# A change to a kernel

A Trainium2 kernel in raw Bass. Each change is traced through the code before it is run; then its result is given, and at the end why.

## The inputs

From the reference program:

~~~python
D_MODEL = 1024
BATCH = 1
SEQ = 512
DEPTH = 2
GRID_W = 64
CTX_LEN = 256
EPS = 1e-6
ADA_CHUNKS = 6
MLA_HEADS = 4
MLA_NOPE = 64
MLA_ROPE = 32
MLA_QK = MLA_NOPE + MLA_ROPE
MLA_V = 64
MLA_Q_LORA = 192
MLA_KV_LORA = 128
ROPE_THETA = 10000.0
Q_BLOCK = 128
GDN_HEADS = 4
GDN_DK = 128
GDN_DV = 128
GDN_CONV = 3
GDN_CHUNK = 64
POOL_WINDOWS = (2, 4, 8, 16)
POOL_GROUP = 64
POOL_WIDTH = POOL_GROUP * len(POOL_WINDOWS)
D_MIX = MLA_HEADS * MLA_V + GDN_HEADS * GDN_DV + POOL_WIDTH
N_EXPERTS = 16
EC_CAPACITY_FACTOR = 2
D_EXPERT = 512
IN_SPLITS = (MLA_Q_LORA, MLA_KV_LORA, MLA_ROPE,
             GDN_HEADS * GDN_DK, GDN_HEADS * GDN_DK, GDN_HEADS * GDN_DV, GDN_HEADS * GDN_DV,
             2 * GDN_HEADS, 2 * GDN_HEADS, POOL_WIDTH)
IN_COLS = sum(IN_SPLITS)
kernel_name = "hybrid_mla_gdn_pool_ecmoe_dit"
~~~

The reference program's inputs, by name, type and shape:

~~~text
x: float32 [1, 512, 1024]
c: float32 [1, 1024]
ctx: float32 [1, 256, 1024]
c_ctx: float32 [1024]
ada_w: float32 [2, 1024, 6144]
ada_b: float32 [2, 6144]
norm1_g: float32 [2, 1024]
norm2_g: float32 [2, 1024]
w_in: float32 [2, 1024, 2672]
mla_q_a_norm: float32 [2, 192]
mla_w_uq: float32 [2, 192, 384]
mla_kv_a_norm: float32 [2, 128]
mla_w_ukv: float32 [2, 128, 512]
mla_q_norm: float32 [2, 96]
mla_k_norm: float32 [2, 96]
gdn_conv_w: float32 [2, 3, 1536]
gdn_a_log: float32 [2, 2, 4]
gdn_dt_bias: float32 [2, 2, 4]
gdn_norm_g: float32 [2, 128]
pool_w: float32 [2, 4, 64, 64]
pool_scale: float32 [2, 256]
w_out: float32 [2, 1024, 1024]
moe_router: float32 [2, 1024, 16]
moe_w_gate: float32 [2, 16, 1024, 512]
moe_w_up: float32 [2, 16, 1024, 512]
moe_w_down: float32 [2, 16, 512, 1024]
~~~

## The kernel

This version passes the check below. Parts that the changes do not touch are left out, as marked.

~~~python
from contextlib import ExitStack
import numpy as np
import concourse.bass as bass
from concourse import mybir
F32 = mybir.dt.float32
ALU = mybir.AluOpType
ACT = mybir.ActivationFunctionType
AX = mybir.AxisListType
P = 128
D = 1024
KD = D // P
CTX = 256
SEQ = 512
T = CTX + SEQ
NT = T // P
CT = CTX // P
# ... lines 17 to 25 left out
WINDOWS = (2, 4, 8, 16)
PG = 64
PAD = 8
N_EXP = 16
F_EXP = 512
FK = F_EXP // P
# ... lines 32 to 38 stand in the diff
FROM = 4
HALF = P // 2
LENT = 4
FIRST_CHUNK = 8
SPARE = (2, 3)
# ... lines 44 to 62 left out
OFF = [int(x) for x in np.cumsum((0,) + SPLITS)]
# ... lines 64 to 67 left out
SLOT_COLS = 256
BANKS = 8
KAB = ROPE + 16
SEGS = ((0, CTX), (CTX, SEQ))
COL_ADA, COL_N1, COL_N2, COL_CONV, COL_KV, COL_GN, COL_Q, COL_PS = 0, 48, 56, 64, 100, 101, 102, 104
N_COLS = 106
IN_LOADS = [("pool", OFF[9], OFF[10]), ("qlkv", 0, SLOT_COLS), ("kvr", SLOT_COLS, OFF[3])]
IN_LOADS += [("qkv%d" % j, OFF[3] + 256 * j, OFF[3] + 256 * (j + 1)) for j in range(6)]
IN_LOADS += [("z%d" % j, OFF[6] + 256 * j, OFF[6] + 256 * (j + 1)) for j in range(2)]
def shape_constants():
    s = np.arange(P)
    out = {"k_ident": np.eye(P, dtype=np.float32)}
    out["k_tri"] = np.stack([s[:, None] <= s[None, :], s[:, None] >= s[None, :]], 1).astype(np.float32)
    lev = np.zeros((P, 2, 4, HALF), np.float32)
    half = HALF * (s // HALF)[:, None] + np.arange(HALF)[None, :]
# ... lines 83 to 87 left out
        lev[:, 1, n - FROM] = same & low_row & ~low_col
    lev[:, :, 2] = (s[:, None] == half)[:, None, :]
    lev[:, 0, 3] = s[:, None] // BLOCK == half // BLOCK
    lev[:, 1, 3] = (s[:, None] // BLOCK) % 2 == (half // BLOCK) % 2
    out["k_lev"] = lev
# ... lines 93 to 99 stand in the diff
    ar = (t // GRID_W).astype(np.float32)[:, None] * inv
    ac = (t % GRID_W).astype(np.float32)[:, None] * inv
    cos = np.concatenate([np.cos(ar), np.cos(ar), np.cos(ac), np.cos(ac)], 1)
    sin = np.concatenate([-np.sin(ar), np.sin(ar), -np.sin(ac), np.sin(ac)], 1)
    tab = np.stack([cos, sin], 1).astype(np.float32)
    out["k_rope"] = np.ascontiguousarray(tab.reshape(SEQ // P, P, 2, ROPE).transpose(1, 0, 2, 3))
    pool = np.zeros((P, 2, 17), np.float32)
    for g, w in enumerate(WINDOWS):
        rows, c = slice(64 * (g % 2), 64 * (g % 2) + 64), g // 2
# ... lines 109 to 114 left out
def build_program(nc, A, out):
    ctx = ExitStack()
    with ctx:
        def sb(name, shape):
            return ctx.enter_context(nc.sbuf_tensor(name, shape, F32))
        def sem(name):
            return ctx.enter_context(nc.semaphore(name))
        xT = sb("xT", [P, KD, T])
        hT = sb("hT", [P, KD, T])
        ring = sb("ring", [P, SLOTS, KD * SLOT_COLS])
        big = sb("big", [P, 12 * T])
        sz = sb("sz", [P, 4 * T])
        dT = sb("dT", [P, 2, T])
        arena = sb("arena", [P, 12 * T])
        ident = sb("ident", [P, P])
        ones = sb("ones", [P, P])
        tri = sb("tri", [P, 2, P])
# ... lines 132 to 140 stand in the diff
        cstage = arena[0:16, 11 * T:11 * T + P]
        cols = sb("cols", [P, N_COLS])
        scol = sb("scol", [P, 2 * KD + 30])
        modraw = sb("modraw", [P, DEPTH * 6 * KD, 2])
        amods = sb("amods", [P, DEPTH, 2, KD, 2])
        mlaw = sb("mlaw", [P, 2 * H * QK + H * (NOPE + DV)])
        wuq = mlaw[:, 0:2 * H * QK].rearrange("p (k c) -> p k c", k=2)
        wukv = mlaw[:, 2 * H * QK:]
        poolw = sb("poolw", [P, 2, P])
        router = sb("router", [P, KD, N_EXP])
        rown = sb("rown", [P, 2, QK])
        gpar = sb("gpar", [P, 2, 8])
        eps = sb("eps", [P, 3])
        small = sb("small", [P, 628])
        psum = ctx.enter_context(nc.psum_tensor("psum", [P, BANKS, 512], F32))
# ... lines 156 to 158 left out
        def at(t, first, shape):
            n = int(np.prod(shape))
# ... lines 161 to 181 left out
        assert 3 * H * QK + 2 * H * ROPE <= 2 * T
        kabrow = arena[64:64 + KAB, 0:T]
        rparts = dT[:, :, :].rearrange("p c t -> p (c t)")[:, 2 * SLOT_COLS:2 * SLOT_COLS + T]
        wr = at(arena, 9 * GH * P, (2, KD, 32))
        UO = (PAD, CTX + 3 * PAD)
# ... lines 187 to 218 left out
        gA = at(dT[:, :, :].rearrange("p c t -> p (c t)"), 2 * SLOT_COLS, (2, 2 * GH, HALF))
# ... lines 220 to 236 left out
        arow = dT[:, :, :].rearrange("p c t -> p (c t)")[:, 0:2 * SLOT_COLS].rearrange("p (a c) -> p a c", a=2)
        ada_rounds = ((0, 2 * KD, 32), (1, 0, 32), (1, 32, 8))
        ada_stage = [at(mlaw, 2 * G1, (2, P)), at(mlaw, 2 * G1, (2, P)),
                     dT[:, :, :].rearrange("p c t -> p (c t)")[:, 2 * T - 2 * P:2 * T].rearrange("p (c m) -> p c m", c=2)]
        hrow = at(big, 0, (NT, D))
        n_slot = KD * SLOT_COLS
        Sl = at(arena, 7 * T + n_slot, (SEQ,))
        Sc = at(arena, 7 * T + n_slot + SEQ, (CTX,))
        tokrow = at(arena, 7 * T + n_slot + SEQ + CTX, (SEQ,))
        hflat = hT[:, :, :].rearrange("p k t -> p (k t)")
        places = [
            [at(big, NT * D, (KD, SLOT_COLS)), at(arena, 7 * T, (KD, SLOT_COLS)), at(sz, 0, (2, D)),
             at(hflat, 0, (2, D)), at(hflat, n_slot, (2, D)), at(hflat, 2 * n_slot, (2, D))],
            [at(big, NT * D, (KD, SLOT_COLS)), xT[:, :, 0:CTX], at(sz, 0, (2, D)), at(arena, 7 * T, (2, D)),
             at(big, CT * D, (2, D)), at(big, CT * D + n_slot, (2, D))]]
        wide_places = [[at(big, NT * D, (KD // 2, 2 * SLOT_COLS)), at(arena, 7 * T, (KD // 2, 2 * SLOT_COLS))],
                       [at(big, NT * D, (KD // 2, 2 * SLOT_COLS)), None]]
        assert CTX == SLOT_COLS and NT * D + n_slot <= 12 * T
        xlat = at(big, 0, (D,))
# ... lines 256 to 262 stand in the diff
        hid = at(arena, 1536 + 2 * HW, (2, HW))
        hidT = at(arena, 1536 + 4 * HW, (2, HW))
        ylat = at(arena, 1536 + 6 * HW, (D,))
        yctx = at(arena, 1536 + 6 * HW + D, (D // 2,))
        gcol = small[:, 0:32].rearrange("p (i w) -> p i w", w=4)
        gnow = small[:, 32:36]
        gb = small[:, 0:96].rearrange("p (w i c) -> p w i c", w=2, i=NT)
        gc = small[:, 96:144].rearrange("p (d i h) -> p d i h", d=2, i=NT)
        beta = small[:, 144:192].rearrange("p (d i h) -> p d i h", d=2, i=NT)
        gc_beta = small[:, 96:192]
        lane_g = small[:, 192:240].rearrange("p (s r) -> p s r", s=3)
        lane_b = small[:, 240:288].rearrange("p (s r) -> p s r", s=3)
        krp = small[:, 436:628].rearrange("p (i c) -> p i c", i=NT)
        rs12 = small[:, 384:396].rearrange("p (i w) -> p i w", w=2)
        ss4 = small[:, 396:404].rearrange("p (n h) -> p n h", n=2)
        nm = small[:, 408:410]
        sm = small[:, 352:360].rearrange("p (n h) -> p n h", n=2)
        rden = small[:, 416:420].rearrange("p (c h) -> p c h", c=2)
        grow = small[0:4 * NT * GH, 468:468 + P]
        gt4 = small[:, 436:468].rearrange("p (q d w h) -> p q d w h", q=2, d=2, w=2)
        aff = small[:, 436:532].rearrange("p (i e) -> p i e", i=NT)
        rt6 = small[:, 368:374]
        rstd6 = small[:, 374:380]
        rbias = small[:, 380:380 + 2 * N_EXP].rearrange("p (c e) -> p c e", c=2)
        mrow = dT[0:4 * KD, :, :].rearrange("p c t -> p (c t)")[:, 0:P]
        modp = small[:, 596:628].rearrange("p (w c k) -> p w c k", w=2, c=2)
# ... lines 289 to 299 stand in the diff
        kkD = [nc.dram_tensor("key_blocks_%d" % l, (NT * GH, P, BLOCK), F32).ap() for l in range(DEPTH)]
        xD = [nc.dram_tensor("inverse_blocks_%d" % l, (2, NT, GH, P, BLOCK), F32).ap() for l in range(DEPTH)]
        modD = [nc.dram_tensor("channel_mods_%d" % l, (2, 2, D), F32).ap() for l in range(DEPTH)]
        hD = [nc.dram_tensor("h_rows_%s" % n, (SEGS[g][1], D), F32).ap() for g, n in enumerate(("ctx", "lat"))]
        slot_full = [sem("slot_full%d" % i) for i in range(SLOTS)]
# ... lines 305 to 315 left out
        NAMES = ["zero", "pcol", "par", "mods1", "mods2", "rinv", "sq1", "sqd1", "hx1", "h1", "sqp1", "sq2", "sqd2", "upad", "pool", "sqm",
                 "abw", "abraw", "abexp", "abln", "gbd", "row1", "rowr", "rowa", "row2", "nm", "rden", "cv1", "qkv", "lsq",
                 "lmul", "osum", "dex", "eb", "dm", "x0", "xd", "away", "ml", "qg", "osq", "mixd", "rmax",
                 "rexp", "aff", "top", "hrow", "att", "tok", "idx", "gath", "sdec", "grow", "gr0", "gr1", "cur", "scat", "arow", "adaw0", "adaw1", "S", "dve", "pool_e",
                 "modw", "modr", "pairs", "lanes", "ldiff", "lexp", "xout", "xin"]
        FIRST_ALONE = ("zero", "scat", "arow", "adaw0", "adaw1")
        LANES = ("pairs", "lanes", "ldiff", "lexp", "xout", "xin")
        COUNT_ON = ("sq1", "sqd1", "hx1", "h1", "sqp1", "sq2", "sqd2", "modw", "modr") + LANES
# ... lines 324 to 348 left out
        def product_ready(eng, key, i=None):
            b, n, per = where[key]
            eng.wait_ge(bank_full[b], plus(n + 1, per, i))
            return psum[:, b, :]
        def read_out(ins, key):
            ins.then_inc(bank_free[where[key][0]], 1)
        def evacuated(eng, key, i=None):
            b, n, per = where[key]
            eng.wait_ge(bank_free[b], plus(n + 1, per, i))
# ... lines 358 to 366 left out
        def row_jobs(l):
# ... lines 368 to 370 left out
            assert len(units) == len(jobs)
# ... lines 372 to 395 left out
        def channel_parameters(eng, l):
            for dst, src in (
# ... lines 398 to 407 left out
                eng.dma_start(dst, src).then_inc(sems[l]["pcol"], 16)
        block = ctx.enter_context(nc.Block())
        @block.tensor
        def _(pe):
# ... lines 412 to 430 left out
            def claim(key):
                while turn[0] % BANKS in held:
                    turn[0] += 1
                b = turn[0] % BANKS
                turn[0] += 1
                bank_unused(b)
                second_of.pop(b, None)
                where[key] = (b, uses[b], 0)
                uses[b] += 1
                return psum[:, b, :]
            def done(ins, key):
                ins.then_inc(bank_full[where[key][0]], 1)
# ... lines 443 to 504 left out
            def ada_turn(n):
# ... lines 506 to 509 left out
                rows_ = slice(0, 4 * count)
# ... lines 511 to 541 left out
            for l in range(DEPTH):
# ... lines 543 to 961 left out
                def out_part(n, ks):
# ... lines 963 to 968 left out
                    for k in ks:
                        if k in OUT_GDN:
                            pe.wait_ge(s["mixd"], k - OUT_GDN[0] + 1)
                        for g, b in out_b[n]:
                            t0, x = SEGS[g]
# ... lines 974 to 991 left out
                def router_bias():
                    b = claim(("rb", l))
                    for c in range(2 if need_ctx else 1):
                        for k in range(KD):
                            m = pe.matmul(b[:, c * N_EXP:(c + 1) * N_EXP], lhsT=mods_of[l][:, 3 * KD + k, c:c + 1].to_broadcast(
                                [P, P]), rhs=router[:, k, :], start=k == 0, stop=k == KD - 1)
                    done(pe.transpose(b[0:4 * KD, P:2 * P], modp.rearrange("p w c k -> p (w c k)"), ident[:, :]), ("rb", l))
                def router_part(ks):
                    for k in ks:
                        r = 32 * (k % 4)
                        for g, b in rp:
                            evacuated(pe, ("y", l, k, g))
                            t0, n = SEGS[g]
# ... lines 1005 to 1031 left out
                for i in tiles:
                    m = pe.matmul(b[:, i * N_EXP:(i + 1) * N_EXP], lhsT=rparts[:, i * P:(i + 1) * P],
                                  rhs=sum_of_32[:, 0:N_EXP], start=True, stop=True)
                done(m, ("rt", l))
                def token_major(ts):
                    for i in ts:
                        for q in range(2):
                            key = ("hr", l, i, q)
                            b = claim(key)
                            for j in range(4):
                                m = pe.transpose(b[:, j * P:(j + 1) * P], xT[:, 4 * q + j, i * P:(i + 1) * P],
                                                 ident[:, :])
# ... lines 1044 to 1056 stand in the diff
                    ada_turn(2)
                    for a in range(ADA_LATE, len(ADA_ALL)):
                        ada_load(0)
# ... lines 1060 to 1073 stand in the diff
                by_dma = need_ctx
                seq += ["c%d%d" % (k, 0 if by_dma else 1) for k in halves]
                def pair(claim_, done_, weights_, free_, here, i, nxt):
                    def by_rows(n, names):
                        banks, ws = [], []
                        for half in range(2):
# ... lines 1080 to 1082 left out
                            for q in range(2):
# ... lines 1084 to 1086 left out
                                for k in ks:
                                    for e in range(2):
                                        m = pe.matmul(b[e * CAP_L:(e + 1) * CAP_L, 0:2 * P], lhsT=xs[:, k, e, 0:CAP_L],
                                                      rhs=w[e][:, 2 * (k - ks[0]) + q, :],
                                                      start=k == 0, stop=k == KD - 1)
                                if half and need_ctx:
                                    for k in range(KD):
                                        for e in range(2):
                                            for f in range(2):
                                                r = (2 * e + f) * CAP_C
                                                v = ws[2 * k // KD][e]
                                                m = pe.matmul(b[r:r + CAP_C, 2 * P:3 * P], lhsT=xs[:, k, e, CAP_L:CAP],
# ... lines 1099 to 1104 left out
                    def turn_hidden(q):
                        b = claim_("h%d" % q)
                        evacuated(pe, here("u%d" % q), i)
                        for j in range(3 if need_ctx else 2):
                            m = pe.transpose(b[:, j * P:(j + 1) * P], hid[:, q, j * P:(j + 1) * P], ident[:, :])
                        done_(m, "h%d" % q)
                    def down(q, ys):
                        w = [weights_(8 + 2 * q + e, 2) for e in range(2)]
                        evacuated(pe, here("h%d" % q), i)
                        for c in range(2):
                            for f in range(2):
                                for e in range(2):
                                    m = pe.matmul(ys[c][e * CAP_L:(e + 1) * CAP_L, :],
                                                  lhsT=hidT[:, q, f * P + e * CAP_L:f * P + (e + 1) * CAP_L],
# ... lines 1119 to 1122 left out
                        if need_ctx:
                            for f in range(2):
                                for c in range(2):
                                    for e in range(2):
                                        r = (2 * c + e) * CAP_C
                                        h0 = 2 * P + (2 * e + f) * CAP_C
                                        m = pe.matmul(ys[2][r:r + CAP_C, :], lhsT=hidT[:, q, h0:h0 + CAP_C],
# ... lines 1130 to 1141 left out
                    if nxt is None and by_dma:
                        pe.wait_ge(s["arow"], 16)
                        for k in range(KD):
                            b = claim_("r%d" % k)
                            for t in range(SEQ // P):
                                m = pe.transpose(b[:, t * P:(t + 1) * P], sumrow[:, t, k * P:(k + 1) * P],
                                                 ident[:, :])
# ... lines 1149 to 1263 left out
        def _(sp):
            sp.dma_start(big[:, 0:CT * D].rearrange("p (i d) -> p i d", i=CT),
                         A["ctx"][0].rearrange("(i p) d -> p i d", p=P)).then_inc(s_staged, 16)
# ... lines 1267 to 1287 left out
            def part_of_pair(n, l, first, part):
                e, m = expert_part(part)
                if m < 4:
                    w = A["moe_w_gate"] if m < 2 else A["moe_w_up"]
                    k0 = m % 2 * (KD // 2)
                    src = w[l, first + e].rearrange("(p k) f -> p k f", p=P)[:, k0:k0 + KD // 2, :]
                else:
                    src = A["moe_w_down"][l, first + e].rearrange("(k p) d -> p k d", p=P)[:, 2 * (m - 4):2 * (m - 4) + 2, :]
                if part < SLOTS:
                    sp.dma_start(slot(n, KD // 2, 2 * SLOT_COLS), src).then_inc(slot_full[slot_of[n]], 16)
                else:
# ... lines 1299 to 1301 left out
                    elif m < 4:
                        src = src.rearrange("p k (j c) -> p (k j) c", j=2)
                    sp.dma_start(dst, src).then_inc(place_full[(part - SLOTS) // 2], 16)
# ... lines 1305 to 1318 left out
            for l in range(DEPTH):
                while loads[n][0] in ("ada", "in", "out"):
                    kind, m, g = loads[n]
                    if kind == "in":
                        columns(n, A["w_in"][m], *IN_LOADS[g][1:])
                        if IN_LOADS[g][0] == "kvr":
                            c0 = IN_LOADS[g][2] - IN_LOADS[g][1]
                            dst = ring[:, slot_of[n], :].rearrange("p (k c) -> p k c", k=KD)[:, :, c0:c0 + 16]
                            src = A["w_in"][m].rearrange("(k p) c -> p k c", p=P)[:, :, OFF[7]:OFF[9]]
                            sp.dma_start(dst, src).then_inc(sems[l]["abw"], 16)
                    else:
# ... lines 1330 to 1335 left out
                        else:
                            src = A["w_out"]
# ... lines 1338 to 1370 left out
        def _(act):
            act.dma_start(ident[:, :], A["k_ident"]).then_inc(s_ident, 16)
# ... lines 1373 to 1376 left out
            act.dma_start(iota[:, :], A["k_iota"]).then_inc(s_sum, 16)
# ... lines 1378 to 1398 left out
            def ada_out(a):
# ... lines 1400 to 1410 left out
                if to_memory:
# ... lines 1412 to 1414 left out
                    for c in range(2):
                        act.dma_start(adaD[c, :, c0:c0 + SLOT_COLS], arow[c:P:32, a % 2, :]).then_inc(sems[0]["adaw%d" % (a % 2)], 16)
# ... lines 1417 to 1481 left out
            for l in range(DEPTH):
# ... lines 1483 to 1764 left out
                read_out(act.copy(rparts[:, CTX:T], b), ("rp", l, 1))
# ... lines 1766 to 1771 left out
                act.activation(aff[:, tiles[0]:NT, :], aff[:, tiles[0]:NT, :], ACT.Exp).then_inc(s["rexp"], 1)
                for g in reversed(segs):
                    t0, n = SEGS[g][0] // P, SEGS[g][1] // P
                    here = range(t0, t0 + n)
                    for i in [i for i in here if i in (CT, CT + 1)] + [i for i in reversed(here) if i not in (CT, CT + 1)]:
                        for q in range(2):
                            b = product_ready(act, ("hr", l, i, q))
                            read_out(act.activation(channel_rows(hrow[:, i, :], q), b.rearrange("t (c s k) -> t k (c s)", c=4, k=KD),
                                                    ACT.Copy, scale=rstd6[:, i:i + 1]),
                                     ("hr", l, i, q))
                    for i in here:
                        evacuated(act, ("hr", l, i, 0))
# ... lines 1784 to 1789 stand in the diff
                    for a in range(ADA_LATE, len(ADA_ALL)):
                        ada_out(a)
                    ada_end(len(ADA_ALL) - 1)
                act.preload_act_table_set(SILU)
                hw = 3 * P if need_ctx else 2 * P
                halves = [k for q in range(KD // 2) for k in (q, q + KD // 2)]
                def tokens(name_of, i, q):
# ... lines 1797 to 1802 left out
                def pair(here, i, nxt):
# ... lines 1804 to 1810 left out
                    if nxt:
                        tokens(here, i, 0)
# ... lines 1813 to 1824 left out
                    if nxt:
                        tokens(here, i, 2)
                act.wait_ge(s["modr"], 16 * (l + 1))
                for q in (0, 2):
                    tokens(lambda name: ("first", l, name), None, q)
# ... lines 1830 to 1837 left out
        def _(dve):
            chain = [0, 0]
            def link(ins, l):
                chain[l] += 1
                ins.then_inc(sems[l]["dve"], 1)
                dve.wait_ge(sems[l]["dve"], chain[l])
            def norm(l, which, ks=range(KD)):
                s = sems[l]
                segs = (1, 0) if which == 1 or l == 0 else (1,)
                t0 = 0 if len(segs) == 2 else CTX
# ... lines 1848 to 1851 left out
            def add_squares(l, which, k):
                s = sems[l]
                t0 = 0 if which == 1 or l == 0 else CTX
                if which == 1:
                    t0 = CTX
# ... lines 1857 to 1860 left out
                dve.tensor_tensor(sqsum[:, t0:T], before[:, t0:T], sqb[:, k % 2, t0:T], ALU.add
                                  ).then_inc(s["sqd%d" % which], 2 if k == 1 else 1)
            def modulation(l, part):
                m0, m1 = ((0, 2 * KD), (2 * KD, 6 * KD))[part]
                x = mods_of[l][:, m0:m1, :]
                link(dve.tensor_tensor(x, x, cols[:, m0:m1].unsqueeze(2).to_broadcast([P, m1 - m0, 2]), ALU.add), l)
                m0, c0 = ((KD, COL_N1), (4 * KD, COL_N2))[part]
                dve.scalar_tensor_tensor(
                    out=amod_of[l][:, part, :, :], in0=mods_of[l][:, m0:m0 + KD, :], scalar=1.0,
                    in1=cols[:, c0:c0 + KD].unsqueeze(2).to_broadcast([P, KD, 2]), op0=ALU.add,
# ... lines 1871 to 1889 left out
            for l in range(DEPTH):
# ... lines 1891 to 1956 left out
                def scale_rows(n):
# ... lines 1958 to 1977 left out
                    dve.tensor_reduce(ss4[:, n % 2, :], rtmp, AX.X, ALU.add).then_inc(s["row1"], 1)
# ... lines 1979 to 2179 left out
                for j in range(NT):
                    for n in range(FROM, LEVELS - 1):
                        gdn_between(j, 2 * (n - FROM))
                        for h0, name in ((0, "zo"), (2, "zd")):
                            key = (name, l, j, n)
                            b = product_ready(dve, key)[:, 0:GH * HALF].rearrange("p (d h c) -> p d h c", d=2, h=2)
                            read_out(dve.tensor_tensor(gW[:, :, h0:h0 + 2, :], eyes, b, ALU.subtract), key)
# ... lines 2187 to 2203 left out
                def square_sum(h):
                    dve.wait_ge(s["osq"], GH + h + 1)
                    x = sqb[:, h % 2, t_first:T]
                    dve.tensor_tensor(x, x, qkvT[:, h, t_first:T], ALU.add).then_inc(s["osum"], 1)
                square_sum(0)
                square_sum(1)
                for w, x in enumerate((amod_of[l][:, 1, :, :], mods_of[l][:, 3 * KD:4 * KD, :])):
                    link(dve.tensor_copy(modp[:, w, :, :], x.rearrange("p k c -> p c k")), l)
                link(dve.memset(wr.rearrange("p c k e -> p (c k e)"), 0.0), l)
                for c in range(2):
                    m = dve.tensor_tensor(wr[:, c, :, 0:N_EXP], router[:, :, :],
                                          amod_of[l][:, 1, :, c:c + 1].to_broadcast([P, KD, N_EXP]), ALU.mult)
# ... lines 2216 to 2226 left out
                for k in range(KD):
                    for g in segs:
                        t0, n = SEGS[g]
# ... lines 2230 to 2232 left out
                        read_out(dve.scalar_tensor_tensor(out=x, in0=b[:, 0:n], scalar=mods_of[l][:, 2 * KD + k, 1 - g:2 - g],
                                                          in1=x, op0=ALU.mult, op1=ALU.add), key)
                    if k >= 2:
                        add_squares(l, 2, k - 1)
                    if k == 4:
                        b = product_ready(dve, ("rb", l))
                        n = 2 * N_EXP if need_ctx else N_EXP
                        dve.tensor_copy(small[:, 380:380 + n], b[:, 0:n])
                        read_out(dve.tensor_copy(mrow, b[0:4 * KD, P:2 * P]), ("rb", l))
                if need_ctx:
                    b = product_ready(dve, ("rp", l, 0))
                    read_out(dve.tensor_copy(rparts[:, 0:CTX], b[:, 0:CTX]), ("rp", l, 0))
                b = product_ready(dve, ("rt", l))[:, 0:NT * N_EXP].rearrange("p (i e) -> p i e", i=NT)[:, i0:NT, :]
                nt = NT - i0
                a = aff[:, i0:NT, :]
                r = rt6[:, i0:NT].unsqueeze(2).to_broadcast([P, nt, N_EXP])
                dve.wait_ge(s["rinv"], 2 + 2 * GH)
                read_out(dve.tensor_tensor(a, b, rstd6[:, i0:NT].unsqueeze(2).to_broadcast([P, nt, N_EXP]), ALU.mult),
                         ("rt", l))
                evacuated(dve, ("rt", l))
                for g in segs:
                    x = aff[:, SEGS[g][0] // P:(SEGS[g][0] + SEGS[g][1]) // P, :]
                    link(dve.tensor_tensor(x, x, rbias[:, 1 - g, :].unsqueeze(1).to_broadcast(
                        [P, SEGS[g][1] // P, N_EXP]), ALU.add), l)
                link(dve.tensor_reduce(rt6[:, i0:NT], a, AX.X, ALU.max), l)
                dve.tensor_tensor(a, a, r, ALU.subtract).then_inc(s["rmax"], 1)
                dve.wait_ge(s["rexp"], 1)
# ... lines 2260 to 2304 stand in the diff
                    modulated_slots(lambda dst, x, k, c: dve.tensor_scalar(
                        dst, x, modp[:, 0, c, k:k + 1], modp[:, 1, c, k:k + 1], ALU.mult, ALU.add),
                        b, xs, q, need_ctx, lambda m: read_out(m, key))
                def pair(here, i, nxt):
                    now = gcol[:, bass.ds(i, 1), :] if i is not None else gcol[:, PAIRS - 1:PAIRS, :]
# ... lines 2310 to 2312 left out
                    dve.tensor_copy(gnow.unsqueeze(1), now).then_inc(s["cur"], 1)
# ... lines 2314 to 2316 left out
                    if need_ctx:
                        m = dve.tensor_scalar(Sc, tokrow[:, 0:CTX], gnow[:, 2:3], gnow[:, 3:4], ALU.is_equal,
# ... lines 2319 to 2325 left out
                    if nxt:
                        tokens(here, i, 1)
                    if not nxt and by_dma:
                        for k in range(KD):
                            b = product_ready(dve, here("r%d" % k))
                            x = xT[:, k, CTX:T]
                            read_out(dve.scalar_tensor_tensor(out=x, in0=b, scalar=mods_of[l][:, 5 * KD + k, 0:1],
                                                              in1=x, op0=ALU.mult, op1=ALU.add), here("r%d" % k))
# ... lines 2334 to 2343 left out
                    if nxt:
                        tokens(here, i, 3)
                    for k in halves:
                        for g in reversed(segs):
                            if g and by_dma and nxt:
                                continue
                            t0, n = SEGS[g]
# ... lines 2351 to 2353 left out
                            read_out(dve.scalar_tensor_tensor(out=x, in0=b[:, 0:n],
                                                              scalar=mods_of[l][:, 5 * KD + k, 1 - g:2 - g], in1=x,
                                                              op0=ALU.mult, op1=ALU.add), key)
# ... lines 2357 to 2361 left out
                for q in (1, 3):
                    tokens(lambda name: ("first", l, name), None, q)
# ... lines 2364 to 2371 left out
        def _(pool):
            chain = [0, 0]
            def link(ins, l):
                chain[l] += 1
                ins.then_inc(sems[l]["pool_e"], 1)
                pool.wait_ge(sems[l]["pool_e"], chain[l])
# ... lines 2378 to 2386 left out
            def parameters(l):
                s = sems[l]
                for dst, src in (
# ... lines 2390 to 2402 left out
                    pool.dma_start(dst, src).then_inc(s["par"], 16)
            for l in range(DEPTH):
# ... lines 2405 to 2454 left out
                if l == 0:
                    pool.wait_ge(s_ones, 2)
                    pool.dma_start(accD.rearrange("(i p) d -> p i d", p=P),
                                   zeros.unsqueeze(1).to_broadcast([P, SEQ // P, D])).then_inc(s["scat"], 16)
# ... lines 2459 to 2492 left out
                pool.tensor_tensor(lane_y, across(lane_g), down_(lane_g), ALU.subtract).then_inc(s["ldiff"], 1)
# ... lines 2494 to 2515 left out
                def decays(j):
                    for d in range(2):
# ... lines 2518 to 2521 left out
                        pool.tensor_tensor(gEB[d] if j else gEB0[l][d], gE[j % 2][d] if j else gE0[l][d],
                                           gb[:, 1, i, d * GH:(d + 1) * GH].unsqueeze(2)
                                           .to_broadcast([P, GH, P]), ALU.mult).then_inc(s["eb"], 1)
# ... lines 2525 to 2556 left out
                def decay_state(j, d):
# ... lines 2558 to 2562 left out
                    pool.tensor_tensor(x, x, gt4[:, j % 2, d, 1, :].unsqueeze(2).to_broadcast([P, GH, P]), ALU.mult
# ... lines 2564 to 2630 left out
                        masks(j + 1)
                        one_sided(j + 1)
                pool.wait_ge(s["mods2"], 1)
                evacuated(pool, ("rb", l))
                pool.dma_start(modD[l].rearrange("w c (k p) -> (w c k) p", p=P), mrow).then_inc(s["modw"], 16)
# ... lines 2636 to 2642 stand in the diff
                m.then_inc(s["tok"], 1)
                def scatter(p):
                    evacuated(pool, ("moe", l, "y0"), p)
                    evacuated(pool, ("moe", l, "y1"), p)
                    for e in range(2):
                        pool.wait_ge(s["scat"], 16 * (2 * p + e + 1))
                        of = idx[0:CAP_L, 1, p:p + 1] if e == 0 else idx_odd[:, p:p + 1]
                        pool.indirect_dma_start(accD, bass.IndirectOffsetOnAxis(ap=of, axis=0),
                                                ylat[e * CAP_L:(e + 1) * CAP_L, :], None, compute_op=ALU.add
                                                ).then_inc(s["scat"], 16)
                for p in range(PAIRS):
# ... lines 2654 to 2657 left out
                    for g in reversed(segs):
                        dst, n = (xlat, 2 * CAP_L) if g else (xctx, 2 * CAP_C)
                        if p == 0:
                            pool.wait_ge(s["hrow"], 16 * len(segs))
                            pool.wait_ge(s["idx"], 1 if g else 2)
                        pool.indirect_dma_start(dst[0:n, :], None, hD[g],
                                                bass.IndirectOffsetOnAxis(ap=idx[0:n, g, p:p + 1], axis=0)
# ... lines 2665 to 2669 left out
                    if p >= 2 and need_ctx:
                        if p == 2:
                            evacuated(pool, ("tk", l, 1))
# ... lines 2673 to 2681 left out
def modulated_slots(modulate, b, xs, q, need_ctx, finish):
    for x in range(2):
        k = 2 * q + x
        m = modulate(xs[:, k, :, 0:CAP_L], b[:, x, 0:2 * CAP_L].rearrange("p (e c) -> p e c", e=2), k, 0)
        if need_ctx:
            m = modulate(xs[:, k, :, CAP_L:CAP], b[:, x, 2 * CAP_L:2 * CAP].rearrange("p (e c) -> p e c", e=2), k, 1)
    finish(m)
_INS = ["x", "c", "ctx", "c_ctx", "ada_w", "ada_b", "norm1_g", "norm2_g", "w_in", "mla_q_a_norm", "mla_w_uq",
        "mla_kv_a_norm", "mla_w_ukv", "mla_q_norm", "mla_k_norm", "gdn_conv_w", "gdn_a_log", "gdn_dt_bias",
        "gdn_norm_g", "pool_w", "pool_scale", "w_out", "moe_router", "moe_w_gate", "moe_w_up", "moe_w_down"]
def kernel(**inputs):
# ... lines 2693 to 2696 left out
    for name, a in [(n, inputs[n]) for n in _INS] + list(shape_constants().items()):
        a = np.ascontiguousarray(a)
        arrays["in_" + name] = a
        args[name] = nc.dram_tensor("in_" + name, a.shape, mybir.dt.from_np(a.dtype), kind="ExternalInput").ap()
    out = nc.dram_tensor("out", (1, SEQ, D), F32, kind="ExternalOutput").ap()
# ... lines 2702 to 2704 left out
~~~

## The check

Each version is built for the chip and then run in the instruction-level simulator with its race detector on. The run must end, and the outputs must be finite and agree with the reference within bounds. A version can fail by a data race, a semaphore race, a deadlock, NaN or inf, wrong values, a read of memory that it has not written, or a refusal by the build. The simulator fills memory that was never written with NaN and refuses most reads of bytes that still belong to an earlier tile. The race detector takes semaphore waits and drains, with what follows from them, as order. Queue order serves between TensorE's matmuls and transposes, except in the row-tile case below; on another engine it does not order a compute instruction's write after an earlier compute instruction's read, whatever the distance. It also counts as data races, when nothing orders them, two engines on one PSUM bank and 32-partition quadrant, reads included; two matmuls from different row tiles of one tiling mode into one bank and quadrant; and two Pool instructions in which different Q7 cores both read or both write the same 16 partitions, the cores being counted from each operand's start partition. A wait on an engine's compute instruction covers its earlier compute instructions. Most reads of SBUF or PSUM bytes last written under another tensor's name are refused, padding included.

## Change 1, to the kernel above

~~~diff
--- before.py
+++ after.py
@@ -32,7 +32,9 @@
 CAP_L = 2 * SEQ // N_EXP
 CAP_C = 2 * CTX // N_EXP
 CAP = CAP_L + CAP_C
-CTX_ROW = 32
+HALF_ROW, CTX_ROW = 32, 64
+HALF_SEQ = SEQ // 2
+assert HALF_SEQ == CTX and HALF_SEQ >= CAP_L
 PAIRS = N_EXP // 2
 LEVELS = 7
 BLOCK = 16
@@ -93,7 +95,9 @@
     slots = np.tile(np.arange(CAP_L, dtype=np.float32), (P, 1))
     tokens = s[:, None] + P * np.arange(SEQ // P)[None, :]
     groups = np.concatenate([s[:, None] % 32 == np.arange(32)[None, :], s[:, None] % 8 == np.arange(8)[None, :]], 1)
-    out["k_iota"] = np.concatenate([slots, tokens.astype(np.float32), groups.astype(np.float32)], 1)
+    backwards = np.arange(CAP_L)[None, :] + np.arange(P)[:, None] == CAP_L - 1
+    out["k_iota"] = np.concatenate([slots, tokens.astype(np.float32), groups.astype(np.float32),
+                                    backwards.astype(np.float32)], 1)
     n = ROPE // 4
     inv = np.float32(ROPE_THETA) ** (-np.arange(n, dtype=np.float32) / np.float32(n))
     t = np.arange(SEQ)
@@ -132,9 +136,10 @@
         lev = sb("lev", [P, 2, 4, HALF])
         blocks_in = sb("blocks_in", [P, 2, 2 * GH, BLOCK])
         wbuf = sb("wbuf", [P, 2 * GH * HALF])
-        iota = sb("iota", [P, CAP_L + SEQ // P + 40])
+        iota = sb("iota", [P, CAP_L + SEQ // P + 40 + CAP_L])
         sum_of_32 = iota[:, CAP_L + SEQ // P:CAP_L + SEQ // P + 32]
-        sum_of_8 = iota[0:32, CAP_L + SEQ // P + 32:]
+        sum_of_8 = iota[0:32, CAP_L + SEQ // P + 32:CAP_L + SEQ // P + 40]
+        backwards = iota[0:CAP_L, CAP_L + SEQ // P + 40:]
         rope = sb("rope", [P, SEQ // P, 2, ROPE])
         poolc = sb("poolc", [P, 2, 17])
         pstage = sb("pstage", [P, P])
@@ -256,7 +261,7 @@
         xctx = at(big, D, (D,))
         sumrow = at(big, 2 * D, (SEQ // P, D))
         zeros = sz[:, 2 * D:3 * D]
-        tkw = dT[0:CTX_ROW + N_EXP, :, :].rearrange("p c t -> p (c t)")[:, 2 * SLOT_COLS:2 * SLOT_COLS + SEQ]
+        tkw = dT[0:CTX_ROW + 32, :, :].rearrange("p c t -> p (c t)")[:, 2 * SLOT_COLS:2 * SLOT_COLS + HALF_SEQ]
         xs = at(arena, 0, (KD, 2, CAP))
         HW = 2 * 2 * CAP
         sg = at(arena, 1536, (2, HW))
@@ -289,11 +294,16 @@
         abw = small[:, 192:288].rearrange("p (w i c) -> p w i c", w=2, i=NT)
         ealog = small[:, 288:296]
         abe = small[:, 296:344].rearrange("p (i c) -> p i c", i=NT)
-        top_gate = small[0:CTX_ROW + N_EXP, 44:44 + CAP_L]
-        top_rows = small[0:CTX_ROW + N_EXP, 108:108 + 2 * P].rearrange("p (w c) -> p w c", w=2)
+        top_gate = small[0:CTX_ROW + 32, 44:44 + CAP_L]
+        top_tokf = small[0:CTX_ROW + 32, 108:108 + CAP_L]
+        top_cols = small[0:CAP_L, 172:172 + 2 * (CTX_ROW + 32)].rearrange("p (w r) -> p w r", w=2)
+        top_later = small[:, 380:380 + 2 * N_EXP].rearrange("p (w e) -> p w e", w=2)
+        first_wins = small[:, 548:548 + N_EXP]
+        top_tok = small[:, 564:564 + N_EXP]
+        aff_32 = [small[:, 436 + i * N_EXP:436 + i * N_EXP + 32] for i in range(NT)]
         idx = ctx.enter_context(nc.sbuf_tensor("idx", [P, 2, PAIRS], mybir.dt.uint32))
         idx_odd = ctx.enter_context(nc.sbuf_tensor("idx_odd", [CAP_L, PAIRS], mybir.dt.uint32))
-        top_token = ctx.enter_context(nc.sbuf_tensor("top_token", [CTX_ROW + N_EXP, CAP_L], mybir.dt.uint32))
+        top_token = ctx.enter_context(nc.sbuf_tensor("top_token", [CTX_ROW + 32, CAP_L], mybir.dt.uint32))
         adaD = nc.dram_tensor("ada_rows", (2, 4, DEPTH * 6 * D), F32).ap()
         accD = nc.dram_tensor("moe_rows", (SEQ, D), F32).ap()
         gD = [nc.dram_tensor("decay_rows_%d" % l, (2, 2, NT, GH, P), F32).ap() for l in range(DEPTH)]
@@ -1044,13 +1054,14 @@
                             done(m, key)
                 token_major((CT, CT + 1))
                 pe.wait_ge(s["aff"], 1)
+                b = claim(("aT", l))
                 for g in segs:
-                    key = ("aT", l, g)
-                    b = claim(key)
                     t0, n = SEGS[g]
                     for i in range(n // P):
-                        m = pe.transpose(b[0:N_EXP, i * P:(i + 1) * P], aff[:, t0 // P + i, :], ident[:, :])
-                    done(m, key)
+                        r = HALF_ROW * (i * P // HALF_SEQ) if g else CTX_ROW
+                        c = i * P % HALF_SEQ
+                        m = pe.matmul(b[r:r + 32, c:c + P], lhsT=aff_32[t0 // P + i], rhs=ident[:, :], start=True, stop=True)
+                done(m, ("aT", l))
                 token_major([i for i in reversed(tiles) if i not in (CT, CT + 1)])
                 if l == 0:
                     ada_turn(1)
@@ -1060,14 +1071,26 @@
                         ada_load(1)
                     ada_last(len(ADA_ALL) - 1)
                 stay_warm(WARM_TOP[l])
-                pe.wait_ge(s["top"], len(segs))
-                for g in reversed(segs):
-                    key = ("tk", l, g)
-                    b = claim(key)
-                    r = slice(0, N_EXP) if g else slice(CTX_ROW, CTX_ROW + N_EXP)
-                    for w in range(2):
-                        m = pe.transpose(b[:, w * N_EXP:(w + 1) * N_EXP], top_rows[r, w, :], ident[r, r])
-                    done(m, key)
+                np_ = CTX_ROW + 32 if need_ctx else CTX_ROW
+                pe.wait_ge(s["top"], 1)
+                b = claim(("tT", l))
+                for w, rows_ in enumerate((top_tokf, top_gate)):
+                    m = pe.transpose(b[0:CAP_L, w * P:w * P + np_], rows_[0:np_, :], ident[0:np_, 0:np_])
+                done(m, ("tT", l))
+                evacuated(pe, ("tT", l))
+                b = claim(("tk", l, 1))
+                for c in range(0, P, CAP_L):
+                    pe.matmul(b[c:c + CAP_L, 0:2 * N_EXP], lhsT=ident[0:CAP_L, 0:CAP_L],
+                              rhs=top_cols[:, :, 0:N_EXP], start=True, stop=True)
+                    m = pe.matmul(b[c:c + CAP_L, 2 * N_EXP:4 * N_EXP], lhsT=backwards,
+                                  rhs=top_cols[:, :, HALF_ROW:HALF_ROW + N_EXP], start=True, stop=True)
+                done(m, ("tk", l, 1))
+                if need_ctx:
+                    b = claim(("tk", l, 0))
+                    for c in range(0, P, CAP_C):
+                        m = pe.matmul(b[c:c + CAP_C, 0:2 * N_EXP], lhsT=ident[0:CAP_C, 0:CAP_C],
+                                      rhs=top_cols[0:CAP_C, :, CTX_ROW:CTX_ROW + N_EXP], start=True, stop=True)
+                    done(m, ("tk", l, 0))
                 outs = ["y0", "y1"] + (["yc"] if need_ctx else [])
                 seq = ["g0", "g1", "u0", "u1", "h0", "x0", "x1", "h1"] + outs + ["x2", "x3"]
                 halves = [k for q in range(KD // 2) for k in (q, q + KD // 2)]
@@ -1784,6 +1807,7 @@
                         evacuated(act, ("hr", l, i, 1))
                     act.dma_start(hD[g].rearrange("(i p) d -> p i d", p=P), hrow[:, t0:t0 + n, :]
                                   ).then_inc(s["hrow"], 16)
+                act.wait_ge(s["modw"], 16 * (l + 1))
                 if l == 0:
                     ada_turned(1)
                     ada_turned(2)
@@ -2260,45 +2284,58 @@
                 link(dve.tensor_reduce(rt6[:, i0:NT], a, AX.X, ALU.add), l)
                 link(dve.reciprocal(rt6[:, i0:NT], rt6[:, i0:NT]), l)
                 dve.tensor_tensor(a, a, r, ALU.mult).then_inc(s["aff"], 1)
-                np_ = CTX_ROW + N_EXP if need_ctx else N_EXP
+                np_ = CTX_ROW + 32 if need_ctx else CTX_ROW
                 w = tkw[0:np_, :]
-                dve.wait_ge(s["tok"], 1)
-                for g in segs:
-                    r = slice(0, N_EXP) if g else slice(CTX_ROW, CTX_ROW + N_EXP)
-                    b = product_ready(dve, ("aT", l, g))
-                    read_out(dve.tensor_copy(tkw[r, 0:SEGS[g][1]], b[0:N_EXP, 0:SEGS[g][1]]), ("aT", l, g))
-                for g in segs:
-                    evacuated(dve, ("aT", l, g))
+                b = product_ready(dve, ("aT", l))
+                read_out(dve.tensor_copy(w, b[0:np_, 0:HALF_SEQ]), ("aT", l))
+                evacuated(dve, ("aT", l))
                 for r8 in range(CAP_L // 8):
                     best = top_gate[0:np_, 8 * r8:8 * r8 + 8]
                     link(dve.max(best, w), l)
                     link(dve.max_index(top_token[0:np_, 8 * r8:8 * r8 + 8], best, w), l)
                     if r8 < CAP_L // 8 - 1:
                         link(dve.match_replace(w, best, w, -1.0), l)
+                dve.tensor_copy(top_tokf[0:np_, :], top_token[0:np_, :]).then_inc(s["top"], 1)
+                b = product_ready(dve, ("tT", l))[0:CAP_L, 0:2 * P].rearrange("p (w r) -> p w r", w=2)
+                read_out(dve.tensor_copy(top_cols[:, :, 0:np_], b[:, :, 0:np_]), ("tT", l))
+                b = product_ready(dve, ("tk", l, 1))[:, 0:4 * N_EXP].rearrange("p (h w e) -> p h w e", h=2, w=2)
+                link(dve.tensor_copy(top_later, b[:, 1, :, :]), l)
+                link(dve.tensor_tensor(first_wins, b[:, 0, 1, :], top_later[:, 1, :], ALU.is_ge), l)
+                link(dve.scalar_tensor_tensor(out=top_tok, in0=b[:, 0, 0, :], scalar=-float(HALF_SEQ),
+                                              in1=top_later[:, 0, :], op0=ALU.add, op1=ALU.subtract), l)
+                link(dve.tensor_tensor(top_tok, top_tok, first_wins, ALU.mult), l)
+                link(dve.scalar_tensor_tensor(out=top_tok, in0=top_tok, scalar=float(HALF_SEQ), in1=top_later[:, 0, :],
+                                              op0=ALU.add, op1=ALU.add), l)
+                of = top_tok.rearrange("p (i e) -> p i e", e=2)
+                gates = b[:, 0, 1, :].rearrange("p (i e) -> p i e", e=2)
+                later = top_later[:, 1, :].rearrange("p (i e) -> p i e", e=2)
+                for e in range(2):
+                    r = slice(e * CAP_L, (e + 1) * CAP_L)
+                    m = dve.tensor_copy(idx[r, 1, :], of[r, :, e])
+                m.then_inc(s["idx"], 1)
+                if need_ctx:
+                    c = product_ready(dve, ("tk", l, 0))[:, 0:2 * N_EXP].rearrange("p (w i e) -> p w i e", w=2, e=2)
+                    for e in range(2):
+                        r = slice(e * CAP_C, (e + 1) * CAP_C)
+                        m = dve.tensor_copy(idx[r, 0, :], c[r, 0, :, e])
+                    m.then_inc(s["idx"], 1)
+                dve.tensor_copy(idx_odd[:, :], of[0:CAP_L, :, 1])
+                for n in range(2):
+                    r = slice(n * CAP_L, (n + 1) * CAP_L)
+                    dve.tensor_copy(gcol[r, :, 0], of[r, :, n])
+                    m = dve.tensor_tensor(gcol[r, :, 1], gates[r, :, n], later[r, :, n], ALU.max)
+                read_out(m, ("tk", l, 1))
+                if need_ctx:
+                    for n in range(P // CAP_C):
+                        r = slice(n * CAP_C, (n + 1) * CAP_C)
+                        m = dve.tensor_copy(gcol[r, :, 2:4], c[r, :, :, n % 2].rearrange("p w i -> p i w"))
+                    read_out(m, ("tk", l, 0))
                 for g in reversed(segs):
-                    r, cap = (slice(0, N_EXP), CAP_L) if g else (slice(CTX_ROW, CTX_ROW + N_EXP), CAP_C)
-                    for x, src in enumerate((top_token, top_gate)):
-                        m = dve.tensor_copy(top_rows[r, x, :].rearrange("p (a c) -> p a c", c=cap),
-                                            src[r, 0:cap].unsqueeze(1).to_broadcast([N_EXP, P // cap, cap]))
-                    m.then_inc(s["top"], 1)
-                for g in reversed(segs):
-                    b = product_ready(dve, ("tk", l, g))[:, 0:2 * N_EXP].rearrange("p (w i e) -> p w i e", w=2, e=2)
-                    cap, w0 = (CAP_L, 0) if g else (CAP_C, 2)
-                    for e in range(2):
-                        r = slice(e * cap, (e + 1) * cap)
-                        m = dve.tensor_copy(idx[r, g, :], b[r, 0, :, e])
-                    m.then_inc(s["idx"], 1)
-                    for n in range(P // cap):
-                        r = slice(n * cap, (n + 1) * cap)
-                        m = dve.tensor_copy(gcol[r, :, w0:w0 + 2], b[r, :, :, n % 2].rearrange("p w i -> p i w"))
-                    if g:
-                        m = dve.tensor_copy(idx_odd[:, :], b[0:CAP_L, 0, :, 1])
-                    read_out(m, ("tk", l, g))
                     evacuated(dve, ("tk", l, g))
                 hw = 3 * P if need_ctx else 2 * P
                 halves = [k for q in range(KD // 2) for k in (q, q + KD // 2)]
                 by_dma = need_ctx
-                dve.wait_ge(s["tok"], 2)
+                dve.wait_ge(s["tok"], 1)
                 def tokens(name_of, i, q):
                     key = name_of("x%d" % q)
                     b = product_ready(dve, key, i)[:, 0:4 * CAP].rearrange("p (k c) -> p k c", k=2)
@@ -2636,7 +2673,6 @@
                 pool.wait_ge(s["modw"], 16 * (l + 1))
                 pool.dma_start(modp, modD[l].rearrange("w c (p k) -> p w c k", k=KD)).then_inc(s["modr"], 16)
                 product_ready(pool, ("rt", l))
-                pool.memset(tkw, -2.0).then_inc(s["tok"], 1)
                 for j in range(SEQ // CAP_L):
                     m = pool.tensor_scalar(tokrow[:, j * CAP_L:(j + 1) * CAP_L], iota[:, 0:CAP_L], float(j * CAP_L),
                                            None, ALU.add)
~~~

### Trace

1. Hunks in order.
 - Constants: `HALF_ROW, CTX_ROW = 32, 64`, `HALF_SEQ = 256`, and an assert.
 - `k_iota` gains 64 columns, `backwards`.
 - SBUF `iota` goes from 108 to 172 columns; `sum_of_8` gets an end; `backwards` is a new view.
 - `tkw` becomes dT rows 0:96, flat 512:768.
 - New views of `small`: `top_gate` 44:108, `top_tokf` 108:172, `top_cols` 172:364 (rows 0:64), `top_later` 380:412, `first_wins` 548:564, `top_tok` 564:580, `aff_32`. `top_token` has 96 rows.
 - PE: one bank `aT` filled by matmuls.
 - PE: `top` waited to 1, a `tT` bank, then `tk` banks filled by matmuls.
 - ACT: a wait on `modw`.
 - DVE: one `aT` copy, then a merge of two half lists; `tok` now 1.
 - Pool: the `tkw` memset and its `tok` increment go.

2. Constants. CAP_L = 1024/16 = 64 and CAP_C = 512/16 = 32. `backwards` is [128,64], true where column + row = 63. Columns total 64+4+40+64 = 172, equal to the new `iota`. `sum_of_8` is 100:108, eight columns as before, and `backwards` is 108:172. SBUF growth is 256 bytes per partition, too little to sum.

3. `aT` matmuls. Lat i = 0,1,2,3 gives r = 0,0,32,32 and c = 0,128,0,128, from aff tiles 2..5; ctx gives r = 64, c = 0,128. lhsT is [128,32] and rhs is [128,128], so K = 128 each time and every matmul sits in the one full row tile at column tile 0, 32 or 64. For two TensorE writes, the Trainium skill's PSUM page names different row tiles as the case that collides on one bank; these matmuls share one row tile, so queue order suffices between them. Each is `start=True, stop=True`; cleared bits leave the data alone, so earlier columns survive.

4. Does `aff_32` read unwritten bytes? For i = 5 it spans 516:548, while `aff` ends at 532. Columns 532:548 lie in `krp` (436:628, tile 3) and, on rows 0:96, in `grow` (468:596), all under the name `small`. The writers of `krp` are in lines left out; its view covers all 128 partitions. The extra 16 columns become `aT` rows 48:64, because the contraction keeps each lhsT column in its own output row. Rows 48:64 are never taken: the later rhs slices use columns 0:16, 32:48 and 64:80. No printed line shows a fault.

5. DVE selection. `product_ready(dve, ("aT", l))` covers all six matmuls (four in layer 1). np_ is 96 in layer 0 and 64 in layer 1, and rows 0:np_ × 256 columns are all written. `tkw` overlaps `rparts` 0:256, which PE read for `rt`. DVE has already passed `product_ready(dve, ("rt", l))`, so that write follows the read. `evacuated(dve, ("aT", l))` precedes `max`. Each of the 8 rounds links `max`, `max_index` and, except the last, `match_replace`. The copy to `top_tokf` therefore reads settled `top_token`, and its increment on `top` covers `top_gate` also.

6. What did the removed memset's `tok` carry? It followed Pool's `modw` wait, so it ordered later work after the DMA that reads `mrow` (dT rows 0:32, flat 0:128). `arow` is flat 0:512 and ACT writes it in `ada_out`. Could ACT now overwrite `mrow` early? The new `act.wait_ge(s["modw"], 16 * (l + 1))` stands before the ada calls. `modw` is in COUNT_ON, whose printed uses count across layers (16, then 32). `tkw` at 512 is outside `mrow`. The wait closes this. It cannot deadlock from printed lines: Pool issues the DMA after `mods2` and `rb`, which precede the ACT tail.

7. `tok`. Pool now increments once, after `tokrow`; DVE waits for 1. Whether another engine waits for 2 stands in left-out lines; none is printed.

8. `tT`. PE waits `top` ≥ 1 and transposes [np_,64] with `ident[0:np_,0:np_]` into columns 0:np_ and 128:128+np_ of rows 0:64. DVE reads exactly `b[:, :, 0:np_]`. Its `read_out` frees the bank, and `evacuated(pe, ("tT", l))` lets PE read `top_cols` only after that copy completes. PE and DVE alternate here with no cycle.

9. `tk`. For c = 0, 64: K = 64, M = 64, outputs in columns 0:32 (identity) and 32:64 (reversed), rows c:c+64. Row tile is the same, column tiles 0 and 64. Ctx: c = 0,32,64,96 with K = 32, M = 32, in its own bank. Start partitions are all legal. rhs is [64,2,16] against a flat 32-column output; the element counts agree. `backwards` was loaded with `iota`, whose `sum_of_32` PE already used for `rt`.

10. Is the merge right? With A descending over tokens 0:256 and B over 256:512, max(A[k], B[63-k]) for k = 0..63 is the top 64 of the union. `first_wins` = A ≥ B. `top_tok` = (a − 256 − b)·win + 256 + b, which is a when win = 1 and b + 256 when 0. The gate is the max of the same pair, so index and gate agree slot by slot. Values stay far below 2^24. Ties go to the lower token. Slot order changes, but `gcol` and `idx` share it. Ctx takes ranks 0:32, as `top_cols[0:32]`.

11. Same-engine hazards on DVE. `top_later`, `first_wins` and all three `top_tok` writes are linked; the last link precedes the `idx`, `idx_odd` and `gcol` copies. `top_later` overwrites `rbias` after its linked reads. Two-input operations take at most one PSUM tensor: `b`/`top_later`, `gates`/`later`. SBUF pairs start at partition 0, and at partition 64 the other operand is in PSUM.

12. `idx_odd` is written after the `idx` increment, so could `scatter` read it early? `read_out(m, ("tk", l, 1))` comes after it, Pool's printed `evacuated(pool, ("tk", l, 1))` still uses that key, and `scatter` waits for `y0`, which descends from DVE's tokens issued after the `tk` waits. Ordered. `idx` increments stay lat first, then ctx, matching Pool's waits for 1 and 2.

13. Overlaps in `small`. `top_cols`, `top_tokf` and `top_gate` keep the old column span 44:364 and widen the rows. The new columns 548:580 lie in `grow` and `krp` tiles 3 and 4; the old `aff` already overwrote part of `grow`, so its DMA must be finished by then. The `krp` readers are in left-out lines. `modp` at 596 is untouched.

14. Weighing. No fault follows from printed lines. The riskiest new access is the `mrow`/`arow` reuse without the memset's wait, closed by `act.wait_ge(s["modw"], 16 * (l + 1))`. Remaining doubt: hidden `tok` or `top` waits, the stale columns 532:548, and the three-dimensional rhs. The version is forecast to pass.

Verdict before the run: it passes the check (chance of passing: 77 in 100).

### Result

The version passed the check.

## Why change 1 passed

A near version failed with a data race:

~~~text
RaceCondition: Single-core race (core 0)
WRITE(dT) without proper synchronization with prior op READ(dT) that updates modw_0 to 16, but this WRITE only waited on modw_0 >= 0. The prior op is SDMA packets on SWDGE queue 0 (qPoolDynamic) engines 0,1,2,3,4,5,6,7,8,9,10,11,12,13,14,15 (#19 on engine 0).
Prior Instruction I-13184 :  PL DMACopy wait:S[bank_free1]>=53 out=[dt.float32@channel_mods_0_set:[[128, 32], [1, 128]]] in=[dt.float32@dT_set:[[1536, 32], [1, 128]]] queue=qPoolDynamic mode=Copy oob_is_err=True cce_op=AluOpType.bypass single_packet=False ant_dge_precooked=False  update:S[modw_0]+=16
[cut]
~~~

From that version to this one:

~~~diff
--- before.py
+++ after.py
@@ -1808,4 +1808,5 @@
                     act.dma_start(hD[g].rearrange("(i p) d -> p i d", p=P), hrow[:, t0:t0 + n, :]
                                   ).then_inc(s["hrow"], 16)
+                act.wait_ge(s["modw"], 16 * (l + 1))
                 if l == 0:
                     ada_turned(1)
~~~

The easiest place to break was the reuse of `dT`. `mrow` is `dT` rows 0:32, flat columns 0:128. Pool's DMA `pool.dma_start(modD[l]...` reads it and raises `modw`. `arow` views flat columns 0:512 of the same tensor, and the printed part of `ada_out` sends `arow` rows to memory by DMA; the lines that fill `arow` are left out.

Before the change, Pool ran `pool.wait_ge(s["modw"], 16 * (l + 1))`, then `pool.memset(tkw, -2.0).then_inc(s["tok"], 1)`, and DVE waited for `tok` before its `aT` copies. That gave later work a path back to the finished DMA. The change removes the memset and that DVE wait.

The added `act.wait_ge(s["modw"], 16 * (l + 1))`, placed before `ada_turned(1)`, restores the order on ACT itself. The near version differs only by that line. Its message names a write to `dT` that "only waited on modw_0 >= 0" against the read by `I-13184`, whose input is `dT_set:[[1536, 32], [1, 128]]`, exactly `mrow`. The writer is cut off; likely it is an ACT write of `arow` rows in layer 0's ada calls after the added wait. The deciding rule comes from the message and the check: an engine's write must be ordered after the DMA that reads those bytes, as by a wait on that DMA's semaphore, directly or through another semaphore.

On a chip. No chip run of this version is shown, and a pass in the simulator leaves that open.

The trace in hindsight. The forecast was right, and step 6 decided it: it asked what the removed `tok` carried, found `mrow` under `arow`, and closed it with the ACT wait that the near version lacks. Step 13 is right that "the new columns 548:580 lie in `grow` and `krp` tiles 3 and 4". `krp` has 32 columns per tile from 436, so tile 3 is 532:564 and tile 4 is 564:596; the tiles are right. Steps 4, 6, 7 and 13 rested on left-out lines (writers of `krp`, the ACT write of `arow`, hidden waits on `tok`, readers of `krp`); step 13 also guessed that the DMA of `grow` was finished. The pass settles these in the simulator, and the three-dimensional rhs doubted in step 14.

To carry over. When a change removes an instruction that waited on a DMA's semaphore and then raised its own, list every later write to the buffer that DMA reads and check that its engine still waits on that DMA, directly or through another semaphore.
